# A change to a kernel

A Trainium2 kernel in Tile. Each change is traced through the code before it is run; then its result is given, and at the end why.

## The inputs

From the reference program:

~~~python
D_MODEL = 1024
BATCH = 1
SEQ = 512
DEPTH = 1
HEAD_DIM = 64
RET_HEADS = 8
DSA_HEADS = 8
RET_WIDTH = RET_HEADS * HEAD_DIM
DSA_WIDTH = DSA_HEADS * HEAD_DIM
MIX_WIDTH = RET_WIDTH + DSA_WIDTH
IDX_HEADS = 8
IDX_DIM = 64
TOPK_MAX = 256
RET_CHUNK = 128
Q_BLOCK = 128
D_FF = 2816
CONV_WIDTH = 3
ROPE_THETA = 10000.0
EPS = 1e-6
IN_SIZES = (RET_WIDTH, RET_WIDTH, RET_WIDTH, RET_WIDTH,
            DSA_WIDTH, HEAD_DIM, HEAD_DIM,
            IDX_HEADS * IDX_DIM, IDX_DIM, IDX_HEADS)
IN_WIDTH = 4 * RET_WIDTH + DSA_WIDTH + 2 * HEAD_DIM + IDX_HEADS * IDX_DIM + IDX_DIM + IDX_HEADS
DEPTH_2 = 2
N_A_LAYERS = DEPTH_2 // 2
N_B_LAYERS = DEPTH_2 - N_A_LAYERS
HGRN_EXPAND = 128
HGRN_HEADS = D_MODEL // HGRN_EXPAND
HGRN_DK = HGRN_EXPAND
HGRN_DV = D_MODEL // HGRN_HEADS
HGRN_D_KEY = HGRN_HEADS * HGRN_DK
HGRN_D_VAL = HGRN_HEADS * HGRN_DV
HGRN_CHUNK = 64
NSA_HEADS = 16
NSA_KV_HEADS = 4
NSA_GROUP = NSA_HEADS // NSA_KV_HEADS
N_BRANCH = 3
CMP_BLOCK = 32
def setup_inputs(seed=0):
    out = dict(first_inputs(seed))
    for name, value in second_inputs(seed + 1).items():
        if name != "x":
            out[name + "_2"] = value
    return out
def setup_inputs(seed=0):
    import zlib
    import numpy as np
    out = dict(_drawn_inputs(seed))
    spreads = {}
    factors = {'mix_norm_post': 3.308,
     'ffn_norm_pre': 3.174,
     'ffn_norm_post': 4.669,
     'conv_b': 6.691,
     'ada_b_2': 3.399,
     'norm_mix_2': 8.0,
     'norm_ffn_2': 8.0,
     'hgrn_out_norm_2': 8.0,
     'kv_ada_b_2': 8.0,
     'kv_norm_2': 27.059,
     'nsa_k_norm_2': 25.988,
     'cmp_pos_2': 30.129,
     'nsa_q_norm_2': 27.963}
    for name, (base, spread) in spreads.items():
        noise = np.random.default_rng([zlib.crc32(name.encode()), seed]).standard_normal(out[name].shape)
        drawn = base * np.exp(spread * noise) if base else spread * noise
        out[name] = __import__('jax').numpy.asarray(drawn.astype(out[name].dtype))
    for name, factor in factors.items():
        out[name] = (out[name] * factor).astype(out[name].dtype)
    return out
~~~

## The kernel

This version passes the check below. Parts that the changes do not touch are left out, as marked.

~~~python
from contextlib import ExitStack
import numpy as np
import concourse.bass as bass
import concourse.tile as tile
from concourse import mybir
from concourse._compat import with_exitstack
F32 = mybir.dt.float32
F32R = mybir.dt.float32r
BF16 = mybir.dt.bfloat16
U8 = mybir.dt.uint8
AF = mybir.ActivationFunctionType
ALU = mybir.AluOpType
AX = mybir.AxisListType
P = 128
S = 512
D = 1024
NT = S // P
KD = D // P
# ... lines 19 to 60 left out
def body(ctx: ExitStack, tc: tile.TileContext, A: dict, out: bass.AP, dbg=None, stop=None):
    nc = tc.nc
    PSUM = bass.MemoryType.PSUM
    V, SC, G, T = nc.vector, nc.scalar, nc.gpsimd, nc.tensor
# ... lines 65 to 68 left out
    def pool(stack, name, bufs=1, space=None, side="left"):
        kw = {"side": side, "reuse_waits": "tile"} if space is None else {"space": space}
        return stack.enter_context(tc.tile_pool(name=nm(name), bufs=bufs, **kw))
    def mk(p, shape, dt=F32, tag=None, bufs=None):
        tag = tag or nm("t")
        kw = {} if bufs is None else {"bufs": bufs}
        return p.tile(list(shape), dt, tag=tag, name=nm(tag), **kw)
    def dump(name, aps):
        if dbg is not None and name in dbg:
            for i, a in enumerate(aps):
                nc.sync.dma_start(dbg[name][i], a)
    cp = pool(ctx, "const")
    wp = pool(ctx, "weights")
    stAda = ExitStack()
    ap_ = pool(stAda, "ada", side="right")
    sp = pool(ctx, "small")
    ps_state = {}
    def psum(**sizes):
# ... lines 87 to 90 left out
        ps_state["pools"] = {
            n: st.enter_context(tc.tile_pool(name=nm("ps" + n), bufs=b, space=PSUM, reuse_waits="tile"))
            for n, b in sizes.items()}
        assert sum(sizes.values()) <= 8
    def bank(tag="bank"):
        return mk(ps_state["pools"][tag], [P, 512], tag=tag)
# ... lines 97 to 102 left out
    x0 = [mk(xpl, [P, D]) for _ in range(NT)]
    ident = mk(cp, [P, P])
    nc.sync.dma_start(ident, A["ident"])
# ... lines 106 to 108 left out
    V.tensor_copy(identb, ident)
# ... lines 110 to 120 left out
    at = {}
    def addrows(name, ap):
        at[name] = sum(r.shape[0] for r in rows)
        rows.append(ap.rearrange("(r p) -> r p", p=P))
# ... lines 125 to 142 left out
    def load_rows(g):
# ... lines 144 to 149 left out
            a, b = max(pos, g * P), min(pos + n, (g + 1) * P)
            if a < b:
                nc.sync.dma_start(rt[a - g * P:b - g * P, :], r[a - pos:b - pos, :])
            pos += n
        b = bank()
        T.transpose(b[:, :P], rt, ident)
        V.tensor_copy(cols[:, g * P:(g + 1) * P], b[:, :P])
    def col(name, k=0, n=1):
# ... lines 158 to 163 stand in the diff
            raw = mk(wp, [P, WN], tag="wraw", bufs=3)
            o = 0
            r3 = raw[:, :kk * n].rearrange("p (k n) -> p k n", n=n)
            for v in views:
# ... lines 168 to 175 stand in the diff
                lo[:, :kk * n].rearrange("p (k n) -> p k n", n=n))
    last_lo = [None]
    PRIO = 600
    n_inst = [-200]
    def dense_T(act, w, cranges, evac, tag="acc"):
        n = sum(c1 - c0 for c0, c1 in cranges)
        K = len(act)
        if n > 256:
            accs = [bank(tag)[:, :n] for _ in range(NT)]
        else:
            two = [bank(tag) for _ in range(2)]
            accs = [two[t // 2][:, (t % 2) * 256:(t % 2) * 256 + n] for t in range(NT)]
        step = max(1, WN // n)
        for kp in range(0, K, step):
            kk = min(step, K - kp)
            hi, lo = load_w([w[kp * P:(kp + kk) * P, c0:c1] for c0, c1 in cranges], kk, n)
            for t in range(NT):
                ts_ = slice(t * P, (t + 1) * P)
                for j in range(kk):
                    ah, al = act[kp + j]
                    first, last = kp + j == 0, kp + j == K - 1
                    odd = n <= 256 and t % 2 == 1
                    T.matmul(accs[t], ah[:, ts_], hi[:, j, :], start=first and not odd, stop=False, skip_group_check=odd)
                    T.matmul(accs[t], ah[:, ts_], lo[:, j, :], start=False, stop=False, skip_group_check=odd)
                    T.matmul(accs[t], al[:, ts_], hi[:, j, :], start=False, stop=last, skip_group_check=odd)
# ... lines 201 to 208 stand in the diff
        K = len(act)
        npc = -(-K // 8)
        step = -(-K // npc)
        for kp in range(0, K, step):
            kk = min(step, K - kp)
            yield (kp, kk) + load_w([w[kp * P:(kp + kk) * P, c0:c0 + n]], kk, n)
    def dense_F(act, w, c0, n=P, tag="acc", split=False):
        a = bank(tag)[:n]
        if split:
            pieces = list(pieces_F(act, w, c0, n))
            for h in HALVES:
                for piece in pieces:
                    dense_piece(act, piece, (a[:, h], h, h.start == 0))
        else:
            for piece in pieces_F(act, w, c0, n):
                dense_piece(act, piece, (a, slice(0, S), True))
                fill()
        return a
    def dense_halves(act, w, chunks, evac, tag="acc"):
        pieces = {c: list(pieces_F(act, w, c * P, P)) for c in chunks}
        for n, h in enumerate(HALVES):
            for c in chunks:
                a = bank(tag)[:, :HALF]
# ... lines 232 to 234 left out
    def dense_piece(act, piece, part):
        K = len(act)
        kp, kk, hi, lo = piece
        a, h, own = part
        for j in range(kk):
# ... lines 240 to 242 left out
            T.matmul(a, hi[:, j, :], ah, start=k == 0 and own, stop=False, skip_group_check=not own)
            T.matmul(a, hi[:, j, :], al, start=False, stop=False, skip_group_check=not own)
            T.matmul(a, lo[:, j, :], ah, start=False, stop=k == K - 1, skip_group_check=not own)
# ... lines 246 to 248 left out
    def fill():
        for _ in range(rate[0]):
# ... lines 251 to 256 left out
    def ada_block(w, c0, done):
        box = {}
# ... lines 259 to 275 left out
    def ada_mod(key, w, bias, gain, nw):
        c = mk(cp, [P, nw, KD], tag=key + "c")
        def colblock(which, half):
            def done(a):
# ... lines 280 to 283 left out
                dst = c[:, which, o:o + 4]
# ... lines 285 to 298 left out
    def rsq(dst, ss, n, width, parts=P):
        V.tensor_scalar(dst, ss, 1.0 / width, EPS, op0=ALU.mult, op1=ALU.add)
        G.tensor_tensor(dst, dst, mhalf[:parts, :n], ALU.pow)
    def new_act(stack, side="right"):
        fp = pool(stack, "act", side=side)
        hi = mk(fp, [P, KD, S], F32R, tag="acthi")
        lo = mk(fp, [P, KD, S], F32R, tag="actlo")
        return [(hi[:, k, :], lo[:, k, :]) for k in range(KD)], hi, lo
    class Stats:
        def __init__(self, pl):
            self.pl, self.acc, self.b, self.n = pl, None, [None, None], [0, 0]
        def add(self, src):
            sq = mk(self.pl, [P, S], tag="sq", bufs=2)
            SC.activation(sq, src, AF.Square)
            if self.acc is None:
                self.acc = sq
            else:
                new = mk(self.pl, [P, S], tag="sqa", bufs=2)
                G.tensor_tensor(new, self.acc, sq, ALU.add)
                self.acc = new
        def total(self, h, src, last):
            if self.b[h] is None:
                self.b[h] = bank()
            b = self.b[h]
            for t in range(2):
                T.matmul(b[:, HALF + t:HALF + t + 1], src[:, t * P:(t + 1) * P], ones,
                         start=self.n[h] == 0 and t == 0, stop=last, skip_group_check=True)
            self.n[h] += 1
        def part(self, h, src, last):
            sq = mk(self.pl, [P, HALF], tag="sqh", bufs=4)
            SC.activation(sq, src, AF.Square)
            if self.n[h] == 0 and self.acc is not None:
                self.total(h, self.acc[:, HALVES[h]], False)
            self.total(h, sq, last)
        def rstd(self, h):
            b = self.b[h]
            r = mk(sp, [P, 2], tag="rstd", bufs=2)
            rsq(r, b[:, HALF:HALF + 2], 2, D)
            for t in range(2):
                T.matmul(b[:, t * P:(t + 1) * P], r[:, t:t + 1].to_broadcast([P, P]), ident, start=True, stop=True)
            return b[:, :HALF]
    def norm_act(act, pl, h, rs, scale, shift=None):
        hs = HALVES[h]
        for k in range(KD):
            hi, lo = act[k][0][:, hs], act[k][1][:, hs]
            y = mk(pl, [P, HALF], tag="ymod", bufs=4)
            V.scalar_tensor_tensor(y, xF[:, k, hs], scale(k), rs, op0=ALU.mult, op1=ALU.mult)
            pool_lo = k % 2 == 1
            if shift is not None and pool_lo:
                y2 = mk(pl, [P, HALF], tag="ymod", bufs=4)
                SC.activation(y2, y, AF.Identity, bias=shift(k))
                y = y2
            if shift is None or pool_lo:
                SC.copy(hi, y)
                (G if pool_lo else V).tensor_tensor(lo, y, hi, ALU.subtract)
            else:
                SC.activation(hi, y, AF.Identity, bias=shift(k))
                V.scalar_tensor_tensor(lo, y, shift(k), hi, op0=ALU.add, op1=ALU.subtract)
    def mod_act(act, pl, h, rs, key):
        m = have[key]
        norm_act(act, pl, h, rs, lambda k: m[:, 1, k:k + 1], lambda k: m[:, 0, k:k + 1])
# ... lines 360 to 365 stand in the diff
            T.transpose(b[:, k * P:(k + 1) * P], src[:, k * P:(k + 1) * P], ident)
        sl = (slice(None), slice(k0, k0 + n), slice(t * P, (t + 1) * P))
        split_ps(hi[sl], lo[sl], b[:, :n * P].rearrange("p (k n) -> p k n", k=n))
    def rope(dst, src, tab, tmp, H):
        c = tab[:, 0:1, :].to_broadcast([P, H, 64])
        V.tensor_tensor(dst, src, c, ALU.mult)
        for a, b in ((0, 32), (32, 0)):
            s = tab[:, 1:2, a:a + 32].to_broadcast([P, H, 32])
            V.tensor_tensor(tmp[:, :, a:a + 32], src[:, :, b:b + 32], s, ALU.mult)
        G.tensor_tensor(dst, dst, tmp, ALU.add)
    def stack_q(pl, src, tag, bufs=2):
        b = bank()
        for p in range(2):
            T.transpose(b[:, p * P:(p + 1) * P], src[:, p * P:(p + 1) * P], ident)
        q = mk(pl, [P, 4, P], F32R, tag=tag, bufs=bufs)
        q4 = q.rearrange("p (pr two) t -> p pr two t", two=2)
        b3 = b[:, :2 * P].rearrange("p (pr t) -> p pr t", pr=2)
        for par in range(2):
            ps = b3[par * 64:par * 64 + 64]
# ... lines 385 to 392 stand in the diff
            if 0 <= step + 6 < n and len(units[step + 6]) > 4:
                units[step + 6][4]()
            for k in range(3):
                u = step - LAG[k]
                if 0 <= u < n and units[u][k] is not None:
                    units[u][k]()
# ... lines 399 to 408 stand in the diff
            T.matmul(l[:, :n], q[:, h, :], kh[:, :n], start=True, stop=False)
            T.matmul(l[:, :n], q[:, h, :], kl[:, :n], start=False, stop=False)
            if mask is None:
# ... lines 412 to 437 stand in the diff
            T.transpose(b[:, t * P:(t + 1) * P], srcs(t), ident)
        kh = mk(pl, [P, S], F32R, tag=tag + "h")
        kl = mk(pl, [P, S], F32R, tag=tag + "l")
        split_ps(kh, kl, b)
        return kh, kl
    def bc(ap, H, n, parts=P):
        return ap.unsqueeze(2).to_broadcast([parts, H, n])
    def heads(ap, d=64):
        return ap.rearrange("p (h d) -> p h d", d=d)
    stP, stO = ExitStack(), ExitStack()
    with ExitStack() as st:
        pl = pool(st, "norm")
        r = mk(sp, [P, 4], tag="rstd", bufs=2)
        ss = mk(sp, [P, 4], tag="ss0")
        for t in range(NT):
            jk = mk(pl, [P, D], tag="jk", bufs=2)
            SC.activation(jk, x0[t], AF.Square, accum_out=ss[:, t:t + 1])
        rsq(r, ss, 4, D)
        for k in range(KD):
            b = bank("acc")
            for t in range(NT):
                T.transpose(b[:, t * P:(t + 1) * P], x0[t][:, k * P:(k + 1) * P], ident)
            (SC.copy if k % 2 else V.tensor_copy)(xF[:, k, :], b)
        load_rows(0)
        act, hi, lo = new_act(stP)
        for h in range(2):
            b = bank()
            for t in range(2):
                T.matmul(b[:, t * P:(t + 1) * P], r[:, 2 * h + t:2 * h + t + 1].to_broadcast([P, P]), ident,
                         start=True, stop=True)
            norm_act(act, pl, h, b[:, :HALF], lambda k: col("mix_pre", k))
    stX.close()
    w_in = A["w_in"][0]
# ... lines 471 to 477 stand in the diff
        nc.sync.dma_start(ret, A["ret"])
        bd = mk(mp, [P, P])
        nc.sync.dma_start(bd, A["bd"])
        def roped(t, ps, r, H):
            tm = mk(tp, [P, 512], tag="rt", bufs=1)
            rope(heads(r), heads(ps), rope1[:, t], heads(tm[:, :H * 64]), H)
        def to_F(t, r, dsts):
            b = bank()
            n = r.shape[-1] // P
            for p in range(n):
                T.transpose(b[:, p * P:(p + 1) * P], r[:, p * P:(p + 1) * P], ident)
            for j, d in enumerate(dsts):
                SC.copy(d[:, :, t * P:(t + 1) * P],
# ... lines 491 to 504 stand in the diff
            load_rows(g)
        with tc.issue_after(last_lo[0].ins):
            V.tensor_copy(csil, col("c", 0, KD))
        SC.activation(csil, csil, AF.Silu)
        akh, akl = stack_k(mp, lambda t: ak2[t].rearrange("p a d -> p (a d)"), "ak")
        ikF = mk(mp, [P, S])
        b = bank()
        for t in range(NT):
            T.transpose(b[:, t * P:(t + 1) * P], ik2[t].rearrange("p a d -> p (a d)"), ident)
        SC.copy(ikF, b)
        iqF = [mk(mp, [P, 2, S], tag="F4", bufs=4) for _ in range(2)]
        def ev_iq(t, ps):
            r = mk(tp, [P, 512], tag="rr", bufs=2)
# ... lines 518 to 520 left out
        def ev_aq(t, ps):
            roped(t, ps, aqr[t], 8)
            G.tensor_scalar(aqr[t], aqr[t], 0.125, 0.0, op0=ALU.mult, op1=ALU.add)
        masks = [trib]
        def index_tile(i):
            n = (i + 1) * P
            sc = mk(tp, [P, S], tag="isc", bufs=1)
            for h in range(8):
                l = bank()
                pr, par = divmod(h, 2)
                hs = slice(par * 64, par * 64 + 64)
                T.matmul(l[:, :n], iqF[pr // 2][hs, pr % 2, i * P:(i + 1) * P], ikF[hs, :n], start=True, stop=True)
                rl = mk(tp, [P, S], tag="rel", bufs=2)
                SC.activation(rl[:, :n], l[:, :n], AF.Relu)
                w = iw[i][:, h:h + 1]
                if h == 0:
                    G.tensor_scalar(sc[:, :n], rl[:, :n], w, 0.0, op0=ALU.mult, op1=ALU.add)
                else:
                    V.scalar_tensor_tensor(sc[:, :n], rl[:, :n], w, sc[:, :n], op0=ALU.mult, op1=ALU.add)
            V.tensor_tensor(sc[:, n - P:n], sc[:, n - P:n], tri, ALU.add)
            for r in range(16):
                m8 = mk(sp, [P, 8], tag="m8", bufs=2)
                V.max(m8, sc[:, :n])
                V.match_replace(sc[:, :n], m8, sc[:, :n], GONE)
            mb = mk(mp, [P, S], BF16)
            V.tensor_scalar(mb[:, :n], sc[:, :n], -2e38, NEG, op0=ALU.is_gt, op1=ALU.mult)
            masks.append(mb)
        def sparse_tile(i):
            units = []
            for g in range(2):
# ... lines 551 to 575 stand in the diff
            rqF = mk(mp, [P, 2, S], tag="F4", bufs=4)
            rkF = mk(mp, [P, 2, S], tag="F4", bufs=4)
            kz = [mk(mp, [P, 256], tag=f"kz{t}", bufs=1) for t in range(NT - 1)]
            rv = [mk(mp, [P, 256], tag=f"rv{t}", bufs=1) for t in range(NT)]
            def ev_qk(t, ps):
                r = mk(tp, [P, 512], tag="rr", bufs=2)
                roped(t, ps, r, 8)
                to_F(t, r, [rqF, rkF])
                if t < NT - 1:
                    G.tensor_tensor(heads(kz[t]), heads(r[:, 256:512]), bc(ret[:, 4 * hf:4 * hf + 4], 4, 64), ALU.mult)
            dense_T(act, w_in, [(c0, c0 + 256), (512 + c0, 512 + c0 + 256)], ev_qk)
            def ev_vg(t, ps):
                SC.copy(rv[t], ps[:, 0:256])
                SC.activation(mix[t][:, c0:c0 + 256], ps[:, 256:512], AF.Silu)
            dense_T(act, w_in, [(1024 + c0, 1024 + c0 + 256), (1536 + c0, 1536 + c0 + 256)], ev_vg)
            return rqF, rkF, kz, rv
        def retain(hf, rqF, rkF, kz, rv):
            c0 = hf * 256
            R = mk(mp, [P, 2, P], tag="R", bufs=2)
            for c in range(NT):
                cs = slice(c * P, (c + 1) * P)
                sT = mk(tp, [P, 4, P], tag="sT", bufs=1)
                for par in range(2):
                    hs = slice(par * 64, par * 64 + 64)
                    b = bank()
                    b3 = b[:, :2 * P].rearrange("p (h n) -> p h n", h=2)
                    for pr in range(2):
                        T.matmul(b3[:, pr, :], rkF[hs, pr, cs], rqF[hs, pr, cs], start=True, stop=True)
                    V.tensor_tensor(sT.rearrange("p (pr two) n -> p pr two n", two=2)[:, :, par, :], b3,
                                    dec[:, 4 * hf:4 * hf + 4, :].rearrange("p (pr two) n -> p pr two n", two=2)[:, :, par, :],
                                    ALU.mult)
                po = bank()
                for h in range(4):
                    T.matmul(po[:, h * 64:(h + 1) * 64], sT[:, h, :], rv[c][:, h * 64:(h + 1) * 64],
                             start=True, stop=True)
                o = mk(tp, [P, 256], tag="ro", bufs=2)
                if c > 0:
                    for p in range(2):
                        T.matmul(po[:, 256 + p * P:256 + (p + 1) * P], rqF[:, p, cs], R[:, p, :], start=True, stop=True)
                    V.tensor_tensor(heads(o), heads(po[:, 256:512]), bc(ret[:, 8 + 4 * hf:12 + 4 * hf], 4, 64), ALU.mult)
                    V.tensor_tensor(o, po[:, 0:256], o, ALU.add)
                else:
                    SC.copy(o, po[:, 0:256])
                if c < NT - 1:
                    pS = bank()
# ... lines 621 to 624 left out
                    bd3 = bd.unsqueeze(1).to_broadcast([P, 2, P])
                    if c == 0:
                        V.tensor_tensor(R, pS3, bd3, ALU.mult)
                    else:
                        sm_ = mk(tp, [P, 2, P], tag="rsm", bufs=1)
                        V.tensor_tensor(sm_, pS3, bd3, ALU.mult)
                        G.tensor_tensor(R, R, bc(ret[:, 16 + 2 * hf:18 + 2 * hf], 2, P), ALU.mult)
                        V.tensor_tensor(R, R, sm_, ALU.add)
                sq = mk(tp, [P, 512], tag="rt", bufs=1)
                SC.activation(sq[:, :256], o, AF.Square)
                ss = mk(sp, [P, 16], tag="ss16", bufs=4)
                V.tensor_reduce(ss[:, 0:4], heads(sq[:, :256]), axis=AX.X, op=ALU.add)
                rsq(ss[:, 8:12], ss[:, 0:4], 4, 64)
                V.tensor_tensor(heads(o), heads(o), bc(ss[:, 8:12], 4, 64), ALU.mult)
                G.tensor_tensor(mix[c][:, c0:c0 + 256], mix[c][:, c0:c0 + 256], o, ALU.mult)
        dense_T(act, w_in, [(2048, 2560)], ev_aq)
        index_tile(1)
        sparse_tile(0)
        index_tile(2)
        sparse_tile(1)
        p0 = project(0)
        retain(0, *p0)
        index_tile(3)
        sparse_tile(2)
        p1 = project(1)
# ... lines 650 to 660 stand in the diff
        return
    def branch(act, w, pl, gain, tail):
        f = mk(pl, [P, KD, S])
        st_f = Stats(pl)
        for c in range(KD - tail):
            ps = dense_F(act, w, c * P)
            SC.copy(f[:, c, :], ps)
            st_f.add(ps)
        out = []
        def evac(h, hs, c, ps):
            SC.copy(f[:, c, hs], ps)
            st_f.part(h, ps, c == KD - 1)
            if c < KD - 1:
# ... lines 674 to 676 left out
            for c in range(KD):
                V.scalar_tensor_tensor(f[:, c, hs], f[:, c, hs], col(gain, c), rs, op0=ALU.mult, op1=ALU.mult)
                e = V if c % 2 else G
                e.tensor_tensor(xF[:, c, hs], xF[:, c, hs], f[:, c, hs], ALU.add)
                stx.part(h, xF[:, c, hs], c == KD - 1)
            out.append(stx.rstd(h))
        dense_halves(act, w, range(KD - tail, KD), evac)
        return out
    stF, stA = ExitStack(), ExitStack()
    act2, hi, lo = new_act(stA, "left")
    pl = pool(stF, "wout")
    rs = branch(act, A["w_out"][0], pl, "mix_post", 4)
    stO.close()
# ... lines 690 to 693 left out
    dumpF = lambda name: dump(name, [xF[:, :, t * P:(t + 1) * P] for t in range(NT)])
# ... lines 695 to 700 left out
    def hidden(pl, s, hid):
        hi = mk(pl, [P, S], F32R)
        lo = mk(pl, [P, S], F32R)
        split_ps(hi, lo, s)
        hid.append((hi, lo))
    stF = ExitStack()
    pl = pool(stF, "ffn", side="right")
    w_up = A["w_up"][0]
    hid = []
    for j in range(NFF):
        rate[0] = int(j >= 4)
        ys = []
        for c in (j, j + NFF):
            ps = dense_F(act, w_up, c * P, split=j < 2)
            y = mk(pl, [P, S], tag="cy", bufs=4)
            SC.activation(y, ps, AF.Identity, scale=col("conv_w2", c), bias=col("conv_b", c))
# ... lines 717 to 730 left out
    act, hi, lo = new_act(stP)
# ... lines 732 to 754 left out
        pl = pool(stF, "ffn", side="right")
# ... lines 756 to 768 left out
    stO = ExitStack()
    with ExitStack() as st:
# ... lines 771 to 795 left out
        def gates2(fr, qr):
# ... lines 797 to 799 left out
            pr = mk(ht, [P, W2], tag="hp", bufs=1)
# ... lines 801 to 807 left out
        def levels2(fr, k, q, e, pr, ins):
# ... lines 809 to 816 left out
            for x in range(2):
                b = bank()
                b3 = b.rearrange("p (c n) -> p c n", c=4)
                for c in range(NT):
                    cs = slice(x * S + c * P, x * S + (c + 1) * P)
# ... lines 822 to 825 left out
            for n in range(9):
                m = 1 << n
                nb = W2 // (2 * m)
# ... lines 829 to 843 left out
                for x in range(2):
                    b = bank()
                    ax = a[:, x * S:(x + 1) * S]
                    if n < 7:
                        b3 = b.rearrange("p (c n) -> p c n", c=4)
                        for c in range(NT):
                            cs = slice(c * P, (c + 1) * P)
# ... lines 851 to 868 left out
        def values2(p, aD, a1, a2):
            for x in range(2):
                po = bank()
                hs = slice((2 * p + x) * P, (2 * p + x + 1) * P)
# ... lines 873 to 895 left out
        def gate(cb, g, ins):
            with after(ins):
                sg = []
                for r in g:
                    s_ = mk(ht, [P, W2], tag="hk" if r is g[0] else "he", bufs=1)
# ... lines 901 to 912 left out
        fr, qr = project2(0, True)
        for p in range(4):
# ... lines 915 to 920 left out
            if p < 3:
                fr, qr = project2(p + 1)
            if p == 2:
                g0 = gate_in(0)
            if p == 3:
                g1 = gate_in(1)
                stP.close()
                act, hi, lo = new_act(stO)
# ... lines 929 to 933 left out
    def mixer_out(act, stO, w, key, nxt):
        stF, stA = ExitStack(), ExitStack()
        act2, hi, lo = new_act(stA, "left")
        pl = pool(stF, "mout")
# ... lines 938 to 961 left out
    act, hi, lo = new_act(stK)
    for h in range(2):
        SC.copy(rsS[:, HALVES[h]], rs[h])
# ... lines 965 to 971 left out
    with ExitStack() as st:
        kp_ = pool(st, "nsakv")
        gq = mk(kp_, [P, 64])
        nc.sync.dma_start(gq, A["nsa_q_norm_2"][0].partition_broadcast(P))
        V.tensor_scalar(gq, gq, 0.125, None, op0=ALU.mult)
        gk = []
        for j in range(3):
            gk.append(mk(kp_, [P, 64]))
            nc.sync.dma_start(gk[j], A["nsa_k_norm_2"][j].partition_broadcast(P))
        cmpm = mk(kp_, [P, NT, 32])
        nc.sync.dma_start(cmpm, A["cmpm"])
        cmpb = mk(kp_, [P, NT, 32], BF16)
        V.tensor_scalar(cmpb, cmpm, 1.0, 1e30, op0=ALU.subtract, op1=ALU.mult)
        rope2 = mk(kp_, [P, NT, 2, 64])
        nc.sync.dma_start(rope2, A["rope2"])
        kst = {}
        vsel = {}
        stQ, stO = ExitStack(), ExitStack()
        def head_norm(ps, H, dst, gain, tmp):
            n = ps.shape[0]
            SC.activation(tmp, ps, AF.Square)
            ss = mk(sp, [P, 16], tag="ss16", bufs=4)
            V.tensor_reduce(ss[:n, 0:H], heads(tmp), axis=AX.X, op=ALU.add)
            rsq(ss[:n, 8:8 + H], ss[:n, 0:H], H, 64, n)
            V.tensor_tensor(dst, heads(ps), bc(ss[:n, 8:8 + H], H, 64, n), ALU.mult)
            G.tensor_tensor(dst, dst, gain[:n].unsqueeze(1).to_broadcast([n, H, 64]), ALU.mult)
        with ExitStack() as st2:
            qn = pool(st2, "qnorm")
            stT = ExitStack()
            tp = pool(stT, "kvtmp")
            psum(acc=4, bank=2, cmp=2)
            w = A["nsa_w_kv_2"]
            pos = mk(tp, [32, 2, 2, 64])
            for j in range(2):
                for dup in range(2):
                    nc.sync.dma_start(pos[:, j, dup, :], A["cmp_pos_2"][j])
            posT = mk(tp, [P, 2, 32])
            b = bank()
            for j in range(2):
                T.transpose(b[:, j * 32:(j + 1) * 32], pos[:, j].rearrange("p a d -> p (a d)"), ident[:32, :32])
# ... lines 1012 to 1019 stand in the diff
                blocks.append(x2)
                G.memset(x2[64:128, :, S - 16:], 0.0)
                for pr in range(2):
                    ps = dense_F(act, w, j * 256 + pr * P)
                    for par in range(2):
                        h = 2 * pr + par
                        src = ps[par * 64:par * 64 + 64, :]
                        V.tensor_tensor(x2[0:64, h, :].rearrange("p (c r) -> p c r", r=16),
                                        src.rearrange("p (c r) -> p c r", r=16),
                                        posT[0:64, j, 0:16].unsqueeze(1).to_broadcast([64, 32, 16]), ALU.add)
                        V.tensor_tensor(x2[64:128, h, 0:S - 16].rearrange("p (c r) -> p c r", r=16),
                                        src[:, 16:].rearrange("p (c r) -> p c r", r=16),
# ... lines 1032 to 1040 stand in the diff
                    rope(k2[t][:, :, 0, :], heads(kn), rope2[:, t], heads(tm), 4)
                    SC.copy(k2[t][:, :, 1, :], k2[t][:, :, 0, :])
                dense_T(act, w, [(c0, c0 + 512)], ev_kv)
                for h in range(4):
                    kst[name, h] = stack_k(kp_, lambda t: k2[t][:, h].rearrange("p a d -> p (a d)"), f"{name}{h}")
            for j, x2 in enumerate(blocks):
                w1 = A["cmp_w1_2"][j].rearrange("(half r d) n -> half d r n", half=2, d=64)
# ... lines 1048 to 1054 stand in the diff
                        for mc in range(2):
                            T.matmul(pc[mc][:, :124].rearrange("p (h c) -> p h c", h=4),
                                     w1t[:, r, mc * P:(mc + 1) * P], x2v[:, :, 0:31, r0 + r],
                                     start=r0 + r == 0, stop=r0 + r == 15)
                w2 = mk(tp, [P, 2, 64], tag="w2c")
                nc.sync.dma_start(w2, A["cmp_w2_2"][j].rearrange("(k p) n -> p k n", p=P))
                hidc = mk(tp, [P, 2, 124], tag="hidc")
                for mc in range(2):
                    SC.activation(hidc[:, mc, :], pc[mc][:, :124], AF.Silu)
                b = bank()
                if j == 0:
                    for mc in range(2):
                        T.matmul(b[:124, :64], hidc[:, mc, :], w2[:, mc, :], start=mc == 0, stop=mc == 1)
                    kc2 = mk(tp, [124, 2, 64])
                    tm = mk(tp, [P, 256], tag="ktm", bufs=2)
                    head_norm(b[:124, :64], 1, kc2[:, 0:1, :], gk[0], tm[:124, :64])
                    V.tensor_copy(kc2[:, 1, :], kc2[:, 0, :])
                    b2 = bank()
                    T.transpose(b2[:, :124], kc2.rearrange("p a d -> p (a d)"), ident[:124, :124])
                    split_ps(kch[:, :, :31], kcl[:, :, :31], b2[:, :124].rearrange("p (h c) -> p h c", h=4))
                    zz = mk(tp, [P, 4])
                    V.memset(zz, 0.0)
                    V.tensor_copy(kch[:, :, 31], zz)
                    V.tensor_copy(kcl[:, :, 31], zz)
                else:
                    for g in range(4):
                        for mc in range(2):
# ... lines 1082 to 1095 stand in the diff
        wq = A["nsa_w_q_2"][0]
        ps = dense_F(act, wq, D, 48)
        sg = mk(tq, [48, S], tag="p", bufs=4)
        SC.activation(sg, ps, AF.Sigmoid)
        b = bank()
        for t in range(NT):
            T.transpose(b[:, t * 48:(t + 1) * 48], sg[:, t * P:(t + 1) * P], ident[:48, :48])
        V.tensor_copy(gts.rearrange("p t n -> p (t n)"), b[:, :NT * 48])
        units = []
        qpl = {}
        def query(g):
            qpl[g] = [mk(qp, [P, 256], tag=f"qpl{t}", bufs=2) for t in range(NT)]
            def ev_q(t, ps):
                tm = mk(tq, [P, 256], tag="qtm", bufs=2)
                head_norm(ps, 4, heads(qpl[g][t]), gq, tm)
# ... lines 1111 to 1116 stand in the diff
            def pre():
                qro = mk(tq, [P, 256], tag="qro", bufs=2)
                tm = mk(tq, [P, 256], tag="qtm", bufs=2)
                rope(heads(qro), heads(qpl[g][i]), rope2[:, i], heads(tm), 4)
                box["qp"] = stack_q(tq, qpl[g][i], "qs", 4)
                box["qr"] = stack_q(tq, qro, "qs", 4)
            def cmp_scores():
                qs = box["qp"]
                l = bank("l")
                l3 = l[:, :P].rearrange("p (h c) -> p h c", h=4)
                for h in range(4):
                    T.matmul(l3[:, h, :], qs[:, h, :], kch[:, g, :], start=True, stop=False)
                    T.matmul(l3[:, h, :], qs[:, h, :], kcl[:, g, :], start=False, stop=False)
                    T.matmul(l3[:, h, :], identb, cmpb[:, i, :], start=False, stop=True)
                box["ms"] = ms = mk(sp, [P, 16], tag="ms", bufs=2)
                V.tensor_reduce(ms[:, 0:4], l3, axis=AX.X, op=ALU.max)
                box["pcm"] = pcm = mk(tq, [P, 4, 32], tag="pcm", bufs=2)
                V.tensor_tensor(pcm, l3, bc(ms[:, 0:4], 4, 32), ALU.subtract)
                SC.activation(pcm, pcm, AF.Exp)
                V.tensor_tensor(pcm, pcm, cmpm[:, i:i + 1, :].to_broadcast([P, 4, 32]), ALU.mult)
                V.tensor_reduce(ms[:, 4:8], pcm, axis=AX.X, op=ALU.add)
# ... lines 1138 to 1181 stand in the diff
            for i in range(NT):
                us = nsa_units(g, i)
                if g < 3 and i == 2:
                    f0 = us[0][0]
# ... lines 1186 to 1196 stand in the diff
    dumpF("x3")
    if stop == "x3":
        stA.close()
        return
    stF = ExitStack()
    hid = swiglu(1, act, stA, stF)
    op = pool(stF, "out")
    gate = have["m3"]
    for c in range(KD):
        ps = dense_F(hid, A["ffn_w_out_2"][1], c * P)
        V.scalar_tensor_tensor(xF[:, c, :], ps, gate[:, 2, c:c + 1], xF[:, c, :], op0=ALU.mult, op1=ALU.add)
        b = bank()
        for t in range(NT):
            T.transpose(b[:, t * P:(t + 1) * P], xF[:, c, t * P:(t + 1) * P], ident)
        o = mk(op, [P, S], tag="out", bufs=2)
        SC.copy(o, b)
# ... lines 1213 to 1220 left out
def kernel(**inputs):
# ... lines 1222 to 1230 left out
    out = nc.dram_tensor("out_0_dram", (1, S, D), F32, kind="ExternalOutput").ap()
# ... lines 1232 to 1235 left out
~~~

## The check

Each version is built for the chip and then run in the instruction-level simulator with its race detector on. The run must end, and the outputs must be finite and agree with the reference within bounds. A version can fail by a data race, a semaphore race, a deadlock, NaN or inf, wrong values, a read of memory that it has not written, or a refusal by the build. The simulator fills memory that was never written with NaN and refuses most reads of bytes that still belong to an earlier tile. Tile gives a tile its slot at its first write; tiles of one tag take their slots in the order in which the code first writes them, while other ready work may be reordered; a deadlock over slots is found when the kernel is built.

## Change 1, to the kernel above

~~~diff
--- before.py
+++ after.py
@@ -158,6 +158,7 @@
         return cols[:, at[name] + k: at[name] + k + n]
     csil = mk(cp, [P, KD])
     WN = 1024
+    WB = 4
     def load_w(views, kk, n):
         with tc.high_priority(min(PRIO, max(1, n_inst[0]))):
             n_inst[0] += 40
@@ -168,8 +169,8 @@
                 w = v.shape[-1]
                 nc.sync.dma_start(r3[:, :, o:o + w], v.rearrange("(k p) n -> p k n", p=P))
                 o += w
-            hi = mk(wp, [P, WN], F32R, tag="whi", bufs=4)
-            lo = mk(wp, [P, WN], F32R, tag="wlo", bufs=4)
+            hi = mk(wp, [P, WN], F32R, tag="whi", bufs=WB)
+            lo = mk(wp, [P, WN], F32R, tag="wlo", bufs=WB)
             SC.copy(hi[:, :kk * n], raw[:, :kk * n])
             last_lo[0] = V.tensor_tensor(lo[:, :kk * n], raw[:, :kk * n], hi[:, :kk * n], ALU.subtract)
         return (hi[:, :kk * n].rearrange("p (k n) -> p k n", n=n),
@@ -201,8 +202,6 @@
             fill()
         for t in range(NT):
             evac(t, accs[t])
-    HALF = S // 2
-    HALVES = (slice(0, HALF), slice(HALF, S))
     HALF = S // 2
     HALVES = (slice(0, HALF), slice(HALF, S))
     def pieces_F(act, w, c0, n):
@@ -360,6 +359,9 @@
     def split_ps(hi, lo, src):
         SC.copy(hi, src)
         V.tensor_tensor(lo, src, hi, ALU.subtract)
+    def split_sb(hi, lo, src):
+        SC.copy(hi, src)
+        G.tensor_tensor(lo, src, hi, ALU.subtract)
     def transposed_part(hi, lo, src, t, k0, n):
         b = bank()
         for k in range(n):
@@ -385,8 +387,7 @@
             SC.copy(q4[0:64, :, par, :], ps)
             V.tensor_tensor(q4[64:128, :, par, :], ps, q4[0:64, :, par, :], ALU.subtract)
         return q
-    flip = [0]
-    LAG = (0, 2, 4)
+    LAG = (0, 3, 5)
     def run_units(units):
         n = len(units)
         for step in range(-6, n + LAG[-1] + 1):
@@ -399,10 +400,11 @@
             u = step - LAG[2]
             if 0 <= u < n and len(units[u]) > 3 and units[u][3] is not None:
                 units[u][3]()
-    def head_unit(pl, i, qs, h, kk, val, mask, po, sm, nb):
+    def head_pair(pl, i, qs, pr, kk, val, mask, scale, po, first, last, nb):
         n = (i + 1) * P
         box = {}
-        def scores():
+        def scores(par):
+            h = 2 * pr + par
             kh, kl = kk()
             q = qs()
             l = bank("l" if "l" in ps_state["pools"] else "bank")
@@ -412,26 +414,41 @@
                 T.matmul(l[:, n - P:n], identb, trib, start=False, stop=True)
             else:
                 T.matmul(l[:, :n], identb, mask[:, :n], start=False, stop=True)
-            mx = mk(sp, [P, 1], tag="mx", bufs=8)
-            V.tensor_reduce(mx, l[:, :n], axis=AX.X, op=ALU.max, negate=True)
-            box["p"] = p = mk(pl, [P, S], tag="p", bufs=nb)
-            SC.activation(p[:, :n], l[:, :n], AF.Exp, bias=mx, accum_out=sm())
-        def turn():
-            p = box["p"]
+            mx = mk(sp, [P, 3], tag="mx", bufs=8)
+            V.tensor_reduce(mx[:, 0:1], l[:, :n], axis=AX.X, op=ALU.max, negate=True)
+            box[par] = p = mk(pl, [P, S], tag="p", bufs=nb)
+            SC.activation(p[:, :n], l[:, :n], AF.Exp, bias=mx[:, 0:1], accum_out=mx[:, 1:2])
+            V.reciprocal(mx[:, 2:3], mx[:, 1:2])
+            g = scale(h)
+            if g is None:
+                G.tensor_scalar(p[:, :n], p[:, :n], mx[:, 2:3], 0.0, op0=ALU.mult, op1=ALU.add)
+            else:
+                G.tensor_scalar(p[:, :n], p[:, :n], mx[:, 2:3], g, op0=ALU.mult, op1=ALU.mult)
+        def turn(par):
+            p = box[par]
             b = bank()
             for kt in range(i + 1):
                 T.transpose(b[:, kt * P:(kt + 1) * P], p[:, kt * P:(kt + 1) * P], ident)
-            box["pT"] = pT = mk(pl, [P, S], tag="pT", bufs=nb)
-            flip[0] ^= 1
-            if flip[0]:
-                SC.copy(pT[:, :n], b[:, :n])
-            else:
-                V.tensor_copy(pT[:, :n], b[:, :n])
+            if par == 0:
+                for c in ("whi", "wlo"):
+                    box[c] = mk(wp, [P, WN], F32R, tag=c, bufs=WB).rearrange("p (k h t) -> p k h t", h=2, t=P)
+            hi, lo = (box[c][:, :i + 1, par, :] for c in ("whi", "wlo"))
+            split_ps(hi, lo, b[:, :n].rearrange("p (k t) -> p k t", t=P))
         def values():
-            pT = box["pT"]
+            cs = slice(pr * 256, (pr + 1) * 256)
             for kt in range(i + 1):
-                T.matmul(po(), pT[:, kt * P:(kt + 1) * P], val(kt), start=kt == 0, stop=kt == i)
-        return [scores, turn, values]
+                for c in ("whi", "wlo"):
+                    T.matmul(po()[:, cs], val(kt), box[c][:, kt].rearrange("p h t -> p (h t)"),
+                             start=first and kt == 0 and c == "whi", stop=last and kt == i and c == "wlo",
+                             skip_group_check=pr == 1)
+        return [[lambda: scores(0), lambda: turn(0), None], [lambda: scores(1), lambda: turn(1), values]]
+    def put_heads(pl, dst, po):
+        p4 = po.rearrange("p (pr par t) -> p pr par t", pr=2, par=2)
+        s = mk(pl, [P, 2, P], tag="of", bufs=2)
+        for par in range(2):
+            here, there = slice(par * 64, par * 64 + 64), slice(64 - par * 64, 128 - par * 64)
+            SC.copy(s[here], p4[there, :, par, :])
+            V.tensor_tensor(dst[here], p4[here, :, par, :], s[here], ALU.add)
     def stack_k(pl, srcs, tag):
         b = bank()
         for t in range(NT):
@@ -471,7 +488,8 @@
     with ExitStack() as st:
         mp = pool(st, "mix")
         tp = pool(st, "mixtmp")
-        mix = [mk(mp, [P, D]) for _ in range(NT)]
+        mix = [mk(mp, [P, 512]) for _ in range(NT)]
+        oF = mk(mp, [P, 4, S])
         dec = mk(mp, [P, 8, P])
         nc.sync.dma_start(dec, A["dec"])
         ret = mk(mp, [P, 20])
@@ -491,14 +509,14 @@
                         b[:, j * 2 * P:(j + 1) * 2 * P].rearrange("p (k n) -> p k n", k=2))
         ak2 = [mk(mp, [P, 2, 64]) for _ in range(NT)]
         ik2 = [mk(mp, [P, 2, 64]) for _ in range(NT)]
-        av = [mk(mp, [P, 64]) for _ in range(NT)]
+        av = [mk(mp, [P, P], F32R) for _ in range(NT)]
         iw = [mk(mp, [P, 8]) for _ in range(NT)]
         aqr = [mk(mp, [P, 512]) for _ in range(NT)]
         def ev_small(t, ps):
             for src, dst in ((ps[:, 0:64], ak2[t]), (ps[:, 128:192], ik2[t])):
                 roped(t, src, dst[:, 0, :], 1)
                 G.tensor_copy(dst[:, 1, :], dst[:, 0, :])
-            SC.copy(av[t], ps[:, 64:128])
+            split_ps(av[t][:, 0:64], av[t][:, 64:128], ps[:, 64:128])
             SC.activation(iw[t], ps[:, 192:200], AF.Copy, scale=8.0 ** -0.5 * 64.0 ** -0.5)
         dense_T(act, w_in, [(2560, 2688), (3200, 3272)], ev_small)
         for g in range(1, ngrp):
@@ -551,25 +569,15 @@
                 box = {}
                 def pre(g=g, box=box):
                     box["qs"] = stack_q(tp, aqr[i][:, g * 256:(g + 1) * 256], "qs")
-                def po(h, box=box):
+                def po(box=box):
                     if "po" not in box:
                         box["po"] = bank()
-                    return box["po"][:, h * 64:(h + 1) * 64]
-                def sm(h, box=box):
-                    if "sm" not in box:
-                        box["sm"] = mk(sp, [P, 8], tag="sm", bufs=6)
-                    return box["sm"][:, h:h + 1]
-                def end(g=g, box=box):
-                    s_ = box["sm"]
-                    V.reciprocal(s_[:, 4:8], s_[:, 0:4])
-                    V.tensor_tensor(heads(mix[i][:, 512 + g * 256:512 + (g + 1) * 256]), heads(box["po"][:, :256]),
-                                    bc(s_[:, 4:8], 4, 64), ALU.mult)
-                for h in range(4):
-                    u = head_unit(tp, i, lambda box=box: box["qs"], h, lambda: (akh, akl), lambda kt: av[kt], masks[i],
-                                  lambda h=h, po=po: po(h), lambda h=h, sm=sm: sm(h), 2)
-                    u += [end if h == 3 else None]
-                    u += [pre] if h == 0 else []
-                    units.append(u)
+                    return box["po"]
+                for pr in range(2):
+                    units += head_pair(tp, i, lambda box=box: box["qs"], pr, lambda: (akh, akl), lambda kt: av[kt],
+                                       masks[i], lambda h: None, po, pr == 0, True, 2)
+                units[-4] += [None, pre]
+                units[-1] += [lambda g=g, po=po: put_heads(tp, oF[:, 2 * g:2 * g + 2, i * P:(i + 1) * P], po())]
             run_units(units)
         def project(hf):
             c0 = hf * 256
@@ -650,11 +658,11 @@
         retain(1, *p1)
         sparse_tile(3)
         stP.close()
-        dump("mix", mix)
         act, hi, lo = new_act(stO)
-        for k0 in (0, 4):
-            for t in range(NT):
-                transposed_part(hi, lo, mix[t][:, k0 * P:(k0 + 4) * P], t, k0, 4)
+        for t in range(NT):
+            transposed_part(hi, lo, mix[t], t, 0, 4)
+        for k in range(4):
+            split_sb(hi[:, 4 + k], lo[:, 4 + k], oF[:, k])
     if stop == "mix":
         stO.close()
         stAda.close()
@@ -1012,8 +1020,10 @@
             V.tensor_copy(posT.rearrange("p j n -> p (j n)"), b[:, :64])
             kch = mk(kp_, [P, 4, 32], F32R)
             kcl = mk(kp_, [P, 4, 32], F32R)
-            vcbd = mk(kp_, [P, 4, 4, 64])
-            G.memset(vcbd, 0.0)
+            vc = mk(kp_, [P, 4, 2, 64], F32R)
+            vz = mk(tp, [P, 1])
+            G.memset(vz, 0.0)
+            SC.copy(vc.rearrange("p g a d -> p (g a d)"), vz.to_broadcast([P, 512]))
             blocks = []
             for j in range(2):
                 x2 = mk(tp, [P, 4, S])
@@ -1032,9 +1042,9 @@
                                         posT[64:128, j, 16:32].unsqueeze(1).to_broadcast([64, 31, 16]), ALU.add)
             for name, c0, gi in (("sel", 512, 1), ("win", 1024, 2)):
                 k2 = [mk(tp, [P, 4, 2, 64], tag=f"k2_{t}") for t in range(NT)]
-                vsel[name] = [mk(kp_, [P, 256]) for _ in range(NT)]
+                vsel[name] = [mk(kp_, [P, 4, 2, 64], F32R) for _ in range(NT)]
                 def ev_kv(t, ps):
-                    SC.copy(vsel[name][t], ps[:, 256:512])
+                    split_ps(vsel[name][t][:, :, 0, :], vsel[name][t][:, :, 1, :], heads(ps[:, 256:512]))
                     kn = mk(tp, [P, 256], tag="kn", bufs=2)
                     tm = mk(tp, [P, 256], tag="ktm", bufs=2)
                     head_norm(ps[:, 0:256], 4, heads(kn), gk[gi], tm)
@@ -1048,7 +1058,7 @@
                 pc = [bank("cmp") for _ in range(2)]
                 x2v = x2.rearrange("p h (c r) -> p h c r", r=16)
                 for r0 in range(0, 16, 4):
-                    w1t = mk(tp, [P, 4, 256], tag="w1t", bufs=5)
+                    w1t = mk(tp, [P, 4, 256], tag="w1t", bufs=4)
                     for half in range(2):
                         nc.sync.dma_start(w1t[half * 64:half * 64 + 64], w1[half, :, r0:r0 + 4, :])
                     for r in range(4):
@@ -1082,14 +1092,16 @@
                             T.matmul(b[:31, g * 64:(g + 1) * 64], hidc[:, mc, g * 31:(g + 1) * 31], w2[:, mc, :],
                                      start=mc == 0, stop=mc == 1)
                     for h in range(4):
-                        V.tensor_copy(vcbd[32 * h:32 * h + 31, :, h, :], heads(b[:31, :256]))
+                        d = vc[32 * h:32 * h + 31]
+                        split_ps(d[:, :, 0, :], d[:, :, 1, :], heads(b[:31, :256]))
             stT.close()
             stK.close()
             act, hi, lo = new_act(stQ)
             for h in range(2):
                 mod_act(act, qn, h, rsS[:, HALVES[h]], "m2")
         qp = pool(st, "nsaq")
-        otile = [mk(qp, [P, D]) for _ in range(NT)]
+        oF = mk(qp, [P, KD, S])
+        out_act = {}
         gts = mk(qp, [P, NT, 48])
         tq = pool(st, "nsatmp")
         psum(acc=2, l=2, bank=2, po=2)
@@ -1111,6 +1123,15 @@
             dense_T(act, wq, [(g * 256, g * 256 + 256)], ev_q)
             if g == 3:
                 stQ.close()
+                out_act["act"] = new_act(stO)
+                for gg in done:
+                    split_group(gg)
+                done.clear()
+        done = []
+        def split_group(g):
+            _, hi, lo = out_act["act"]
+            for k in (2 * g, 2 * g + 1):
+                split_sb(hi[:, k], lo[:, k], oF[:, k])
         def nsa_units(g, i):
             gs_ = slice(g * 256, (g + 1) * 256)
             box = {}
@@ -1138,44 +1159,43 @@
                 V.tensor_scalar(ms[:, 4:8], ms[:, 4:8], 1e-30, None, op0=ALU.max)
                 V.reciprocal(ms[:, 8:12], ms[:, 4:8])
                 V.tensor_tensor(ms[:, 8:12], ms[:, 8:12], gts[:, i, 4 * g:4 * g + 4], ALU.mult)
+                G.tensor_tensor(pcm, pcm, bc(ms[:, 8:12], 4, 32), ALU.mult)
             def cmp_turn():
                 b = bank()
                 T.transpose(b[:, :P], box["pcm"].rearrange("p h c -> p (h c)"), ident)
-                box["pcT"] = pcT = mk(tq, [P, P], tag="pcT", bufs=3)
-                SC.copy(pcT, b[:, :P])
+                box["pcT"] = pcT = mk(tq, [P, 2, P], F32R, tag="pcT", bufs=2)
+                split_ps(pcT[:, 0], pcT[:, 1], b[:, :P])
             def cmp_values():
-                b = bank()
-                T.matmul(b[:, :256], box["pcT"], vcbd[:, g].rearrange("p h d -> p (h d)"), start=True, stop=True)
-                V.tensor_tensor(heads(otile[i][:, gs_]), heads(b[:, :256]), bc(box["ms"][:, 8:12], 4, 64), ALU.mult)
-            def po(n):
+                for h in range(4):
+                    hs = slice(32 * h, 32 * h + 32)
+                    for c in range(2):
+                        T.matmul(po()[:, h * P:(h + 1) * P], vc[hs, g].rearrange("p a d -> p (a d)"),
+                                 box["pcT"][hs, c, :], start=False, stop=False, skip_group_check=True)
+            def po():
                 if "po" not in box:
                     box["po"] = bank("po")
-                return box["po"][:, n * 64:(n + 1) * 64]
-            def sm(n):
-                if "sm" not in box:
-                    box["sm"] = mk(sp, [P, 16], tag="sm16", bufs=3)
-                return box["sm"][:, n:n + 1]
+                return box["po"]
             def end():
-                s_ = box["sm"]
-                V.reciprocal(s_[:, 8:16], s_[:, 0:8])
-                s2 = s_[:, 8:16].rearrange("p (b h) -> p b h", b=2)
-                V.tensor_tensor(s2, s2, gts[:, i, 16:48].rearrange("p (b h) -> p b h", b=2)[:, :, 4 * g:4 * g + 4], ALU.mult)
-                oc = mk(tq, [P, 8, 64], tag="oc", bufs=1)
-                V.tensor_tensor(oc, heads(box["po"]), bc(s_[:, 8:16], 8, 64), ALU.mult)
-                for br in range(2):
-                    G.tensor_tensor(otile[i][:, gs_], otile[i][:, gs_],
-                                    oc[:, 4 * br:4 * br + 4, :].rearrange("p h d -> p (h d)"), ALU.add)
+                ts_ = slice(i * P, (i + 1) * P)
+                put_heads(tq, oF[:, 2 * g:2 * g + 2, ts_], po())
+                if g == 3:
+                    _, hi, lo = out_act["act"]
+                    split_sb(hi[:, 6:8, ts_], lo[:, 6:8, ts_], oF[:, 6:8, ts_])
+                elif i == NT - 1:
+                    if "act" in out_act:
+                        split_group(g)
+                    else:
+                        done.append(g)
             us = []
             for br, name in enumerate(("sel", "win")):
-                for h in range(4):
-                    n = br * 4 + h
-                    u = head_unit(tq, i, lambda: box["qr"], h, lambda name=name: kst[name, g],
-                                  lambda kt, name=name: vsel[name][kt][:, g * 64:(g + 1) * 64], None,
-                                  lambda n=n: po(n), lambda n=n: sm(n), 4)
-                    u += [end if n == 7 else None]
-                    us.append(u)
+                for pr in range(2):
+                    us += head_pair(tq, i, lambda: box["qr"], pr, lambda name=name: kst[name, g],
+                                    lambda kt, name=name: vsel[name][kt][:, g].rearrange("p a d -> p (a d)"), None,
+                                    lambda h, br=br: gts[:, i, 16 * (br + 1) + 4 * g + h:16 * (br + 1) + 4 * g + h + 1],
+                                    po, br == 0 and pr == 0, br == 1, 4)
+            us[-1] += [end]
+            us[0] += [None, pre]
             us.insert(2, [cmp_scores, cmp_turn, cmp_values])
-            us[0].append(pre)
             return us
         query(0)
         for g in range(4):
@@ -1186,11 +1206,7 @@
                     us[0][0] = lambda f0=f0, g=g: (query(g + 1), f0())
                 units += us
         run_units(units)
-        dump("nsa", otile)
-        act, hi, lo = new_act(stO)
-        for g in range(4):
-            for t in range(NT):
-                transposed_part(hi, lo, otile[t][:, g * 256:(g + 1) * 256], t, 2 * g, 2)
+        act = out_act["act"][0]
     psum(acc=4, bank=4)
     stN.close()
     act, stA = mixer_out(act, stO, A["nsa_w_out_2"][0], "m2", "m3")
~~~

### Trace

1. The hunks in order.
   - `WB = 4` names the old depth of `whi`/`wlo`. A duplicate `HALF`/`HALVES` pair goes.
   - `split_sb` is added: ScalarE copy, then a GpSimd subtract.
   - `flip` goes. `LAG` becomes (0, 3, 5).
   - `head_unit` becomes `head_pair`. Scores normalise `p` on GpSimd, `turn` splits into `whi`/`wlo` tiles of `wp`, and `values` writes `[128, 256]` of a `po` bank.
   - `put_heads` is new, with tag `of`.
   - Mix stage: `mix` is halved, `oF [P,4,S]` is added, `av` becomes `[P,128]` F32R, and the units and final act fill change.
   - NSA key/value stage: `vc [P,4,2,64]` F32R replaces `vcbd`, `vsel` doubles, and `w1t` goes from 5 to 4 buffers.
   - NSA query stage: `oF [P,KD,S]` replaces `otile`. `new_act(stO)` moves into `query(3)`, with `done`/`split_group`.
   - NSA units: `pcm` is normalised early, `pcT` is `[P,2,P]` F32R, and `cmp_values` issues 8 matmuls into `po`. `end` calls `put_heads` and splits. Dumps go.

2. Unit list layout. `run_units` reads index 4 as the prologue and index 3 as the epilogue. Sparse: each g adds 4 units of length 3; `units[-4] += [None, pre]` puts `pre` at index 4 and `units[-1]` gets `end` at 3. NSA: `us[0] += [None, pre]`, `us[-1] += [end]`, then the insert at 2 puts cmp between the first and second pair. Indices agree.

3. Does the longer lag starve tag `p` in the sparse stage, where `nb` is 2? p(u) is written at step u and transposed at step u+3, so p(u+2) waits for turn(u).
   - l(u+2) stays in its bank and l(u+3) is allocated before the bank of turn(u). With the live `po`, that makes l(u+2), l(u+3), po and b(u): four banks.
   - The bank of turn(u-1) is freed by its own split, which waits for neither.
   - The mix stage's `psum(...)` call is left out. Four `bank` slots suffice; whether four exist is not printed.
   - In NSA, `nb` is 4: p(u) to p(u+3) fit, and `l`, `bank` and `po` are separate tags. No cycle is shown there.

4. Can `whi`/`wlo` deadlock against weight loads? A pair at units 2m, 2m+1 allocates at step 2m+3 and is last read at step 2m+6. At most about two pairs overlap.
   - `query` has n=256, so step is 1024//256=4 and it takes two pieces, each consumed by its own matmuls.
   - Worst order is A, B, piece1, piece2, C. C comes at step 2m+7, after A's values at 2m+6. Four slots hold.
   - Size: 1024/(2·128)=4 key tiles, enough for i=3.

5. Layout of `values`. `val(kt)` is [keys, 128] with hi in columns 0–63 and lo in 64–127, so the output partitions hold the hi product and the lo product. The right operand is 256 columns for two heads.
   - `put_heads` with par=0 has here 0:64 and there 64:128; par=1 has here 64:128 and there 0:64. Each sums both halves and writes head 2pr+par into chunk pr at partitions par·64. This is the feature order wanted.
   - The VectorE add takes one PSUM input and one SBUF input, which is legal.
   - GpSimd touches `p`, `pcm`, `oF`, `hi` and `lo`, all in SBUF.

6. Accumulation bits in the NSA `po`. The sole start is sel pr 0, kt 0, `whi`. It clears the bank's bits on all four quadrants and writes columns 0–255.
   - Unit 1's values (step 6 relative) come before unit 2's `cmp_values` (step 7).
   - cmp adds to columns 0–255 and overwrites 256–511, where the bits are clear. sel pr 1 and win then add.
   - Queue order on TensorE holds this, so the arithmetic closes. In the sparse stage, pr 1 likewise meets clear bits.

7. First writes of the new tiles. `vc` is zero-filled from `vz` before `split_ps` writes rows 32h to 32h+30, so row 31 is zero. `oF` chunks 2g, 2g+1 are complete when `end` runs at i=3.
   - `query(3)` runs in the first scores of g=2, i=2, and by then groups 0 and 1 are in `done`. Group 2 goes through `split_group` and group 3 is split per tile. `stQ` is closed before `new_act(stO)`.
   - A fully masked cmp row gives 0 times a finite factor, which is 0.

8. Space. Mix: `mix` −8192 and `oF` +8192, `av` +1024, `of` +2048, `pT` −4096 bytes. NSA key/value: `vsel` +8192, `vc` −2048, `w1t` −4096, about +2 KiB. The query stage falls slightly below the old one (`pT` −8192, `oc` −2048 against `vsel` +8192, `of` +2048, `pcT` +512, `vc` −2048). Totals cannot be formed from the printed lines.

9. The array position of the cmp matmuls. `hs = slice(32 * h, 32 * h + 32)` and `T.matmul(po()[:, h * P:(h + 1) * P], vc[hs, g]..., box["pcT"][hs, c, :], ...)`.
   - h=0 reads partitions 0–31, h=1 32–63, h=2 64–95, h=3 96–127. With K=32 these are row tiles 0, 32, 64 and 96. The starts are legal and match between the operands.
   - Every output is `[128, 128]` in the same `po` bank: columns 0–127, 128–255, 256–383 and 384–511, on all four quadrants.

10. Is anything placed between h=0, c=1 and h=1, c=0? The loop issues them back to back on TensorE. They share no written columns and both operands are ready. The Trainium skill's page on the tensor engine says matmuls in different row groups run concurrently, starting about 4 ns apart. Each streams 128 columns, far longer than that.
    - The PSUM page says different row tiles may not access one bank at the same time, that software must synchronise them, and that disjoint columns do not help. It records the collision at four or more fp32 columns per matmul, and these have 128.
    - Tile gives two TensorE instructions in one bank queue order only, which is not enough across row tiles.

11. Does any line close this? The old `cmp_values` did one K=128 matmul against the block-diagonal `vcbd`, so it had no row tiles. `retain` takes `b = bank()` inside `for par`, although both halves would fit one bank's 512 columns, and `index_tile` takes `l = bank()` per head. Those K=64 row tiles have separate banks; the new K=32 ones have none. The suspicion stays open on every (g, i), at h=0→1, 1→2 and 2→3.

12. Weighing. Layout, bits, slots and first writes close. Sparse-stage bank depth and total space rest on unprinted lines and show no fault. The fault found is four row tiles writing one PSUM bank with nothing between them, present on every schedule. The forecast is a PSUM bank conflict at the first `cmp_values`; the remaining doubt is whether the check models row-tile overlap for these matmuls.

Verdict before the run: it fails with a data race (chance of passing: 38 in 100).

### Result

The version failed with a data race.

~~~text
PsumBankConflict: PSUM bank conflict (core 0): PE WRITE(po_2556_13228) and the earlier PE WRITE(po_2556_13228) both use PSUM bank 6, partitions 0-31, and nothing orders them: the earlier instruction is PE instruction #7345 and engine PE is only synchronized with PE instructions through #7338. PSUM collision: two Tensor Engine matmuls from different row tiles (stationary operands at SBUF partitions 0 and 32, tiling mode 32x128) write the same PSUM bank quadrant (partitions 0-127 and 0-127) without ordering. The PE array runs different row tiles of one tiling mode concurrently; on trn2 this is NRT error 1004 (PSUM_COLLISION) at 4 or more fp32 columns per matmul and silently wrong sums at 1-2 columns.
Prior Instruction I-13246 :  PE Matmult out=[dt.float32@po_2556_13228_set:[[512, 128], [1, 128]]] in=[dt.float32r@pcT_2549_13209_set+128:[[256, 32], [1, 128]], dt.float32r@t_2298_2299_12031_set:[[512, 32], [1, 128]]] start_tensor_calc=False stop_tensor_calc=False tile_size=(32, 128) tile_position=(0, 0) 
Current Instruction I-13247 :  PE Matmult out=[dt.float32@po_2556_13228_set+128:[[512, 128], [1, 128]]] in=[dt.float32r@pcT_2549_13209_set+8192:[[256, 32], [1, 128]], dt.float32r@t_2298_2299_12031_set+16384:[[512, 32], [1, 128]]] start_tensor_calc=False stop_tensor_calc=False tile_size=(32, 128) tile_position=(32, 0) 
~~~

## Trying a fix

Steps 9 to 11 found it: I-13246 (h=0, `tile_position=(0, 0)`) and I-13247 (h=1, `(32, 0)`) write the one `po` bank, number 6. PE instruction #7345 lies beyond the synchronized #7338. The `hs` slices must become full K=128 contractions against a block-diagonal operand.

~~~diff
--- before.py
+++ after.py
@@ -1104,4 +1104,8 @@
         out_act = {}
         gts = mk(qp, [P, NT, 48])
+        pcbd = mk(qp, [P, 2, 4, P], F32R)
+        pz = mk(qp, [P, 1])
+        G.memset(pz, 0.0)
+        SC.copy(pcbd.rearrange("p a h t -> p (a h t)"), pz.to_broadcast([P, 8 * P]))
         tq = pool(st, "nsatmp")
         psum(acc=2, l=2, bank=2, po=2)
@@ -1152,5 +1156,5 @@
                 box["ms"] = ms = mk(sp, [P, 16], tag="ms", bufs=2)
                 V.tensor_reduce(ms[:, 0:4], l3, axis=AX.X, op=ALU.max)
-                box["pcm"] = pcm = mk(tq, [P, 4, 32], tag="pcm", bufs=2)
+                box["pcm"] = pcm = mk(tq, [P, 4, 32], tag="pcm", bufs=1)
                 V.tensor_tensor(pcm, l3, bc(ms[:, 0:4], 4, 32), ALU.subtract)
                 SC.activation(pcm, pcm, AF.Exp)
@@ -1164,12 +1168,13 @@
                 b = bank()
                 T.transpose(b[:, :P], box["pcm"].rearrange("p h c -> p (h c)"), ident)
-                box["pcT"] = pcT = mk(tq, [P, 2, P], F32R, tag="pcT", bufs=2)
-                split_ps(pcT[:, 0], pcT[:, 1], b[:, :P])
-            def cmp_values():
                 for h in range(4):
                     hs = slice(32 * h, 32 * h + 32)
+                    split_ps(pcbd[hs, 0, h, :], pcbd[hs, 1, h, :], b[hs, :P])
+            def cmp_values():
+                for pr in range(2):
                     for c in range(2):
-                        T.matmul(po()[:, h * P:(h + 1) * P], vc[hs, g].rearrange("p a d -> p (a d)"),
-                                 box["pcT"][hs, c, :], start=False, stop=False, skip_group_check=True)
+                        T.matmul(po()[:, pr * 256:(pr + 1) * 256], vc[:, g].rearrange("p a d -> p (a d)"),
+                                 pcbd[:, c, 2 * pr:2 * pr + 2, :].rearrange("p h t -> p (h t)"),
+                                 start=False, stop=False, skip_group_check=True)
             def po():
                 if "po" not in box:
~~~

Every `po` matmul now has K=128, so no row tiles remain there. Off-diagonal zeros are written once, and each turn rewrites only its diagonal. The next turn comes nine steps later, after the values, so one buffer suffices. Space rises by about 1568 bytes, roughly what the change saved in the query stage. The risks are a tight allocation, the new zero fill, and a later fault hidden so far. Chance of passing: 77 in 100.

The patched version passed the check.

The run confirms that full-height contractions against the zero-padded `pcbd` close the conflict and that the allocation fits; the patched version was not run on a chip. It cures the fault: the row-tile change inside `po` is gone. It gives up the second `pcT` and `pcm` buffers, so a later `cmp_turn` waits for the earlier `cmp_values`. The cut of `pcm` to one buffer was not tested alone. No other printed place shows the slip.

## Why change 1 failed

The deciding rule is in the message and in the Trainium skill's PSUM page: different row tiles of one tiling mode may not write one bank quadrant unordered, even at disjoint columns. Before the change, one K=128 matmul on the block-diagonal `vcbd` left no row tiles to collide. A chip would be harmed: the page measures error 1004 at four or more columns, and these have 128. No chip run of the failing version is shown.

The trace in hindsight. Steps 9 to 11 decided it and hold. The recounts hold too: 8 matmuls of 128 columns, values at relative step 6 before `cmp_values` at 7, four `whi` slots, and about 2 KiB more in the key/value stage. Steps 3 and 8 left bank depth and total space open on unprinted lines. The patched version keeps the longer lag, the `whi`/`wlo` tiles and the `vc` layout, and adds about 1568 bytes in the query stage, so the build and simulator accept them. It also keeps step 6's accumulation order in `po`: the lower 256 columns are added to and the upper 256 overwritten. Step 12's doubt, whether the check models row-tile overlap, is settled by the message. No second fault appeared.

To carry over. When matmuls of one tiling mode contract over operand slices that start at different row-tile partitions, such as 0, 32, 64 and 96, or 0 and 64, check that no two from different row tiles write the same PSUM bank quadrant without a wait or an explicit drain that orders them; disjoint columns and TensorE queue order do not protect them.
